# A change to a kernel

A Trainium2 kernel in raw Bass. Each change is traced through the code before it is run; then its result is given, and at the end why.

## The inputs

From the reference program:

~~~python
D_MODEL = 1024
BATCH = 1
SEQ = 256
DEPTH = 1
CHUNK = 64
Q_BLOCK = 128
POOL_WINDOWS = (2, 4, 8, 16)
N_POOL_GROUPS = len(POOL_WINDOWS)
POOL_WIDTH = D_MODEL // 2
POOL_GROUP = POOL_WIDTH // N_POOL_GROUPS
N_HEADS = 4
HEAD_DIM = D_MODEL // 16
V_HEAD_DIM = 2 * HEAD_DIM
QK_WIDTH = N_HEADS * 2 * HEAD_DIM
ATTN_WIDTH = N_HEADS * V_HEAD_DIM
ROT_DIM = HEAD_DIM // 4
ROPE_THETA = 500000.0
N_BRANCHES = 2
IN_WIDTH = POOL_WIDTH + 2 * QK_WIDTH + ATTN_WIDTH + N_BRANCHES * D_MODEL
N_EXPERTS = 32
TOP_K = 4
D_EXPERT = D_MODEL
SWIGLU_LIMIT = 7.0
SWIGLU_ALPHA = 1.702
NORM_EPS = 1e-6
kernel_name = "hybrid_pool_diffattn_moe_block"
_drawn_inputs = setup_inputs
def setup_inputs(seed: int = 0) -> dict:
    key = jax.random.key(seed)
    ks = jax.random.split(key, 26)
    f32 = jnp.float32
    nrm = lambda k, shape, sc: jax.random.normal(k, shape, f32) * sc
    L, D, E, F = DEPTH, D_MODEL, N_EXPERTS, D_EXPERT
    return {
        "x": nrm(ks[0], (BATCH, SEQ, D), 1.0),
        "mix_norm_g": 1.0 + nrm(ks[1], (L, D), 0.05),
        "w_in": nrm(ks[2], (L, D, IN_WIDTH), D ** -0.5),
        "b_branch_gate": nrm(ks[3], (L, N_BRANCHES * D), 0.02),
        "pool_w": nrm(ks[4], (L, N_POOL_GROUPS, POOL_GROUP, POOL_GROUP), POOL_GROUP ** -0.5),
        "pool_scale": 1.0 + nrm(ks[5], (L, POOL_WIDTH), 0.1),
        "pool_up": nrm(ks[6], (L, POOL_WIDTH, D), POOL_WIDTH ** -0.5),
        "q_norm_g": 1.0 + nrm(ks[7], (L, HEAD_DIM), 0.05),
        "k_norm_g": 1.0 + nrm(ks[8], (L, HEAD_DIM), 0.05),
        "lambda_q1": nrm(ks[9], (L, HEAD_DIM), 0.1),
        "lambda_k1": nrm(ks[10], (L, HEAD_DIM), 0.1),
        "lambda_q2": nrm(ks[11], (L, HEAD_DIM), 0.1),
        "lambda_k2": nrm(ks[12], (L, HEAD_DIM), 0.1),
        "subln_g": 1.0 + nrm(ks[13], (L, V_HEAD_DIM), 0.05),
        "attn_up": nrm(ks[14], (L, ATTN_WIDTH, D), ATTN_WIDTH ** -0.5),
        "w_out": nrm(ks[15], (L, D, D), D ** -0.5),
        "ffn_norm_g": 1.0 + nrm(ks[16], (L, D), 0.05),
        "router_w": nrm(ks[17], (L, D, E), D ** -0.5),
        "router_b": nrm(ks[18], (L, E), 0.01),
        "exp_w_gate": nrm(ks[19], (L, E, D, F), D ** -0.5),
        "exp_b_gate": nrm(ks[20], (L, E, F), 0.02),
        "exp_w_up": nrm(ks[21], (L, E, D, F), D ** -0.5),
        "exp_b_up": nrm(ks[22], (L, E, F), 0.02),
        "exp_w_down": nrm(ks[23], (L, E, F, D), F ** -0.5),
        "exp_b_down": nrm(ks[24], (L, E, D), 0.02),
    }
def setup_inputs(seed=0):
    import zlib
    import numpy as np
    out = dict(_drawn_inputs(seed))
    spreads = {}
    factors = {'b_branch_gate': 3.16,
     'lambda_k1': 5.419,
     'exp_b_gate': 7.054,
     'exp_b_up': 8.0,
     'exp_b_down': 6.691}
    for name, (base, spread) in spreads.items():
        noise = np.random.default_rng([zlib.crc32(name.encode()), seed]).standard_normal(out[name].shape)
        drawn = base * np.exp(spread * noise) if base else spread * noise
        out[name] = __import__('jax').numpy.asarray(drawn.astype(out[name].dtype))
    for name, factor in factors.items():
        out[name] = (out[name] * factor).astype(out[name].dtype)
    return out
~~~

## The kernel

This version passes the check below. Parts that the changes do not touch are left out, as marked.

~~~python
from contextlib import ExitStack
import numpy as np
import concourse.bass as bass
from concourse import mybir
ALU = mybir.AluOpType
ACT = mybir.ActivationFunctionType
AX = mybir.AxisListType
F32 = mybir.dt.float32
F32R = mybir.dt.float32r
BF16 = mybir.dt.bfloat16
I32 = mybir.dt.int32
P = 128
D = 1024
S = 256
NT = S // P
NC = D // P
HEADS, HD, VD = 4, 64, 128
# ... lines 18 to 23 left out
E = 32
# ... lines 25 to 27 left out
LIMIT, ALPHA = 7.0, 1.702
# ... lines 29 to 31 left out
HALF = 512
SLOTS = 8
PIECE = NC * HALF
BLOCK = 64
ROUNDS = S // BLOCK
UNROLL = 5
STEPS = E // UNROLL
PIECES_PER_EXPERT = 6
MATRICES = 3
HOLDS = 5
HOLD = 2 * PIECE
ARENA = HOLD + 10896
C_IDENT, C_TRI, C_ONES, C_IOTA, C_INV, C_COS, C_SIN, C_MINUS, C_WIDTH = 0, 128, 256, 384, 448, 512, 528, 544, 545
R_MIXG, R_BGATE, R_PSCALE, R_SUBLN, R_FFNG, R_ROWS = 0, 32, 48, 52, 53, 61
def shape_constants():
# ... lines 47 to 50 left out
    c[:, C_IOTA:C_IOTA + BLOCK] = np.arange(BLOCK)
# ... lines 52 to 55 left out
    ang = np.arange(S, dtype=np.float32)[:, None] * inv[None, :]
# ... lines 57 to 60 left out
def build(nc, A, consts, out):
    with ExitStack() as ctx:
        def sb(name, shape, dt=F32):
            return ctx.enter_context(nc.sbuf_tensor(name, shape, dt))
        def sem(name):
            return ctx.enter_context(nc.semaphore(name))
        ps = ctx.enter_context(nc.psum_tensor("ps", [P, 8, HALF], F32))
# ... lines 68 to 77 left out
        ident = con[:, C_IDENT:C_IDENT + P]
        ones_f = con[:, C_ONES:C_ONES + P]
        iota = con[:, C_IOTA:C_IOTA + BLOCK]
        taken = [0]
        def part(n):
            at = taken[0]
            taken[0] += n
            assert taken[0] <= ARENA, taken[0]
            return arena[:, at:at + n]
        def rounded(at, n):
            return arena_r[:, at:at + n]
# ... lines 89 to 93 left out
        uT = part(NG * (S + PAD)).rearrange("p (g s) -> p g s", g=NG)
        places["p"] = taken[0]
        pT = part(NG * S).rearrange("p (g s) -> p g s", g=NG)
        sums = part(2 * (S + PAD)).rearrange("p (b s) -> p b s", b=2)
        prob = part(2 * 2 * S).rearrange("p (b m s) -> p b m s", b=2, m=2)
        diff = part(2 * S).rearrange("p (b s) -> p b s", b=2)
        diffT = part(2 * S).rearrange("p (b s) -> p b s", b=2)
# ... lines 101 to 113 left out
        hT = part(NC * S).rearrange("p (c s) -> p c s", c=NC)
        places["q"] = taken[0]
        qT = part(HEADS * S).rearrange("p (h s) -> p h s", h=HEADS)
        places["k"] = taken[0]
        kT = part(HEADS * S).rearrange("p (h s) -> p h s", h=HEADS)
        places["gate"] = taken[0]
        gate = part(2 * NC * S).rearrange("p (c s) -> p c s", c=2 * NC)
# ... lines 121 to 126 left out
        part_logit = part(S)
        of_expert = part(2 * E).rearrange("p (h e) -> p h e", h=2)
        def pair(hi, lo, chunks):
            return tuple(rounded(a, chunks * S).rearrange("p (c s) -> p c s", c=chunks) for a in (hi, lo))
        o_split = pair(places["q"], places["k"], HEADS)
        y_split = pair(places["u"], places["p"], NG)
        m_split = pair(places["gate"], places["gate"] + NC * S, NC)
        h_normed = gate[:, 0:NC, :]
        filler = rounded(places["gate"], P + HALF)
        junk = gate[:, NC:, :].rearrange("p (t c) s -> p t (c s)", t=NT)
        taken[0] = places["hT"]
        bias_raw = part(3 * HALF).rearrange("p (k n) -> p k n", k=3)
        bias_rows = rounded(places["hT"], 3 * HALF).rearrange("p (k n) -> p k n", k=3)
        bias_first = rounded(places["q"], 3 * HALF).rearrange("p (k n) -> p k n", k=3)
        h_in_flat = part(HALF)
        h_in = h_in_flat.rearrange("p (c h s) -> p c h s", c=4, h=2)
        junk2 = h_in_flat
        assert taken[0] == places["q"]
        x2T = part(NC * S).rearrange("p (c s) -> p c s", c=NC)
        taken[0] = places["q"]
        h_got = part(HALF)
        act_flat = part(HALF)
        actT = part(NC * BLOCK).rearrange("p (c h s) -> p c h s", c=4, h=2)
        y_e = part(HALF)
# ... lines 151 to 156 stand in the diff
        pickw = part(NT * 2 * BLOCK).rearrange("p (t h s) -> p t h s", t=NT, h=2)
        places["expert"] = taken[0]
        part(2 * P)
        next_e = rounded(places["expert"], P).rearrange("p (h s) -> p h s", h=2)
        this_e = rounded(places["expert"] + P, P).rearrange("p (h s) -> p h s", h=2)
        rank_tab = part(NT * ROUNDS * E).rearrange("p (t n) -> p t n", t=NT)
        comb_tab = part(NT * ROUNDS * E).rearrange("p (t n) -> p t n", t=NT)
        pickT = part(S)
        assert taken[0] <= places["x"]
        taken[0] = places["x"]
        g1 = part(HALF)
        sig = part(HALF)
        gs = part(HALF)
        u1 = part(HALF)
# ... lines 171 to 208 left out
        rows = [(R_MIXG, A["mix_norm_g"].rearrange("l (c p) -> (l c) p", p=P)),
                (R_BGATE, A["b_branch_gate"].rearrange("l (c p) -> (l c) p", p=P)),
                (R_PSCALE, A["pool_scale"].rearrange("l (c p) -> (l c) p", p=P)),
                (R_SUBLN, A["subln_g"]),
                (R_FFNG, A["ffn_norm_g"].rearrange("l (c p) -> (l c) p", p=P))]
        PARAMS = len(params)
# ... lines 215 to 223 stand in the diff
        x_in = [sem(f"x_in{t}") for t in range(NT)]
        x_again = sem("x_again")
        con_in = sem("con_in")
        rows_in = sem("rows_in")
        mix_in = sem("mix_in")
        q_in = [sem(f"q_in{q}") for q in range(3)]
# ... lines 230 to 302 left out
        pick_ready = sem("pick_ready")
        first_pick = sem("first_pick")
        gathered = sem("gathered")
        h_in_ready = sem("h_in_ready")
        g_ready = sem("g_ready")
        sig_ready = sem("sig_ready")
        act_ready = sem("act_ready")
        pick_T = sem("pick_T")
        pickT_ready = sem("pickT_ready")
        expert_step = sem("expert_step")
        hg_ready = sem("hg_ready")
        h_turned = sem("h_turned")
        act_T = sem("act_T")
        actT_ready = sem("actT_ready")
        y_ready = sem("y_ready")
# ... lines 318 to 320 left out
        scattered = sem("scattered")
# ... lines 322 to 328 left out
        def cut(w, half):
            return w[:, :, HALF * half:HALF * (half + 1)]
# ... lines 331 to 357 left out
        def hold(k):
            if k == 0:
                return hold_front.rearrange("p (h x) -> p h x", h=2)
            return ring[:, 2 * (k - 1):2 * k, :]
        def hold_chunks(k):
            return hold(k).rearrange("p h (c n) -> p h c n", c=4)
# ... lines 364 to 377 stand in the diff
            return ap[:, PIECE // PARTS * q:PIECE // PARTS * (q + 1)]
        units = [(t, h) for t in range(NT) for h in range(HEADS)]
        STEPS_ATT = len(units) + 2
        strips = ([("qkv", i) for i in range(6)] + [("u", g) for g in range(NG)]
                  + [("gate", c) for c in range(NC - 1)] + [("group", i) for i in range(2)] + [("gate", NC - 1)]
                  + [("pup", c) for c in range(NC)] + [("gate", NC + c) for c in range(NC)]
# ... lines 384 to 395 left out
                    GA_P + 1: ("gate", 7), PUP_P: ("pup", NC - 1), GB_P: ("gate", 11), GB_P + 1: ("gate", 15),
                    AUP_P: ("aup", NC - 1)}
            if n in last:
                strip_wait(eng, last[n])
            else:
                eng.wait_ge(wo_done, wo_count(1, n - WO_P))
# ... lines 402 to 408 stand in the diff
                    first_half, both_halves = 2 * (n - HOLDS) + 1, 2 * (n - HOLDS) + 2
                    sp.wait_ge(piece_done, of_round + (first_half if halved(n) else both_halves))
                elif not isinstance(r, int):
                    sp.wait_ge(piece_done, r * (E * PIECES_PER_EXPERT))
                elif n == 0:
# ... lines 414 to 423 stand in the diff
                    return
                by_half = "e (h p c) n -> p e h c n" if m == 2 else "e (p h c) n -> p e h c n"
                src = A[name][0].rearrange(by_half, p=P, h=2)[:, bass.ds(expert, 1)].rearrange("p e h c n -> p h (e c n)")
# ... lines 427 to 436 stand in the diff
                    load_matrix(r, 0, n)
                with sp.Fori(1, STEPS) as step:
                    for n in range(PASS):
                        load_matrix(r, step * UNROLL, n)
                for n in range(PASS * STEPS, MATRICES * E):
                    load_matrix(r, 0, n)
            sp.dma_start(xt[:, 0, :], A["x"][0, 0:P, :]).then_inc(x_in[0], 16)
            r0, src = rows[0]
            sp.dma_start(prow[r0:r0 + src.shape[0], :], src).then_inc(mix_in, 16)
            sp.dma_start(xt[:, 1, :], A["x"][0, P:S, :]).then_inc(x_in[1], 16)
# ... lines 447 to 449 left out
            for n, src in enumerate(front):
# ... lines 451 to 457 left out
                sp.dma_start(front_slot(n, wide=src.shape[1] == 4), src).then_inc(slot_in[n % LAND], 16)
                if n == PUP_P + LAND:
                    for k, name in enumerate(("exp_b_gate", "exp_b_up", "exp_b_down")):
                        for row in range(4):
                            half = row // 2
                            sp.dma_start(bias_raw[E * row:E * (row + 1), k, :],
                                         A[name][0][:, HALF * half:HALF * (half + 1)]).then_inc(bias_in, 16)
# ... lines 465 to 468 left out
            for n in range(HOLDS):
# ... lines 470 to 472 left out
            rounds = sp.value_load(rounds_i[0:1, 0:1], min_val=1, max_val=ROUNDS)
            with sp.If(rounds > 1):
                with sp.Fori(1, rounds) as r:
                    for n in range(HOLDS):
                        load_matrix(r, 0, n)
                    load_round(r)
            for i, (t, half) in enumerate(((0, 0), (0, 1), (1, 1))):
                part_cols = slice(HALF * half, HALF * (half + 1))
# ... lines 481 to 487 left out
        def _(pe):
            mm, tr = nc.tensor.matmul, nc.tensor.transpose
# ... lines 490 to 495 left out
            def mm3(dst, a, b, start, stop):
                mm(dst, a[0], b[1], start=start, stop=False)
                mm(dst, a[1], b[0], start=False, stop=False)
                return mm(dst, a[0], b[0], start=False, stop=stop)
            def both(ops, *at):
                return tuple(ap[at] for ap in ops)
# ... lines 502 to 506 left out
            for _ in range(8):
                mm(ps[:, 7, :], filler[:, 0:P], filler[:, P:P + HALF], start=True, stop=True)
            pe.wait_ge(con_in, 16)
            pe.wait_ge(mix_in, 16)
            tr(ps[:, 6, 0:NC], prow[0:NC, :], ident[0:NC, 0:NC]).then_inc(cols_T, 1)
            for t in range(NT):
                pe.wait_ge(x_in[t], 16)
                for q in range(2):
                    for c in range(4):
                        last = tr(ps[:, 2 + 2 * t + q, P * c:P * (c + 1)],
                                  xt[:, t, P * (4 * q + c):P * (4 * q + c + 1)], ident)
                    last.then_inc(h_T, 1)
            def spread_norm():
                pe.wait_ge(rows_in, 16 * 4)
                tr(ps[:, 1, R_BGATE:R_ROWS], prow[R_BGATE:R_ROWS, :],
                   ident[R_BGATE:R_ROWS, R_BGATE:R_ROWS]).then_inc(cols_T, 1)
                pe.wait_ge(diag_ready, NT)
                for k in range(NT):
                    last = mm(ps[:, 7, P * k:P * (k + 1)], ones_f, diag[:, k, :], start=True, stop=True)
# ... lines 526 to 531 left out
            for i, piece in enumerate((Q_P, K_P, V_P)):
                for t in range(NT):
# ... lines 534 to 538 left out
                    elif piece == K_P and t == 0:
                        pe.wait_ge(h_hi, 4)
                        pe.wait_ge(h_lo, 4)
                    for c in range(NC):
                        if piece == Q_P:
# ... lines 544 to 549 left out
                            last = mm(strip_bank(s), hT[:, c, tokens], front_slot(piece)[:, c, :],
# ... lines 551 to 557 left out
            for w in range(2):
                pe.wait_ge(qk_ready, NT * (w + 1))
                for t in range(NT):
                    for h in range(HEADS):
                        last = tr(ps[:, 4 + 2 * w + t, P * h:P * (h + 1)], qk_tok[:, w, t, P * h:P * (h + 1)], ident)
# ... lines 563 to 590 left out
            for step in range(STEPS_ATT):
                if step < len(units):
# ... lines 593 to 600 left out
                    for m in range(2):
                        b = 4 + 2 * (step % 2) + m
                        rows = slice(HD * m, HD * (m + 1))
                        mm(ps[:, b, 0:keys], qT[rows, h, P * t:P * (t + 1)], kT[rows, h, 0:keys],
                           start=True, stop=True)
                    for m in range(2):
                        b = 4 + 2 * (step % 2) + m
                        last = mm(ps[:, b, keys - CHUNK:keys], mask_q[:], mask_k[:],
                                  start=False, stop=True, skip_group_check=True)
# ... lines 610 to 613 left out
                if 1 <= step <= len(units):
# ... lines 615 to 618 left out
                    for kc in range(t + 1):
                        last = tr(ps[:, 2, P * kc:P * (kc + 1)], diff[:, (step - 1) % 2, P * kc:P * (kc + 1)], ident)
                    last.then_inc(diff_T, 1)
                if step >= 2:
# ... lines 623 to 629 left out
                    for kc in range(t + 1):
                        last = mm(ps[:, 3, VD * h:VD * (h + 1)], diffT[:, step % 2, P * kc:P * (kc + 1)],
                                  vtok[:, kc, VD * h:VD * (h + 1)], start=(kc == 0), stop=(kc == t))
                    last.then_inc(o_done, 1)
            def up(kind, piece, src):
                for m in range(NC):
                    strip_start((kind, m))
                    for k in range(4):
                        if m == 0:
                            split_wait(piece, k)
                        last = mm3(strip_bank((kind, m))[:, 0:S],
                                   both(split_slot(piece, wide=True), ALL, k, slice(P * m, P * (m + 1))),
                                   both(src, ALL, k), start=(k == 0), stop=(k == 3))
# ... lines 643 to 649 left out
            for t in range(NT):
                pe.wait_ge(o_normed, t + 1)
                for h in range(HEADS):
                    last = tr(ps[:, 2 + t, P * h:P * (h + 1)], otok[:, t, VD * h:VD * (h + 1)], ident)
# ... lines 654 to 659 left out
            def early_logits():
                pe.wait_ge(rw_ready, 1)
                pe.wait_ge(x2T_even, 2)
                for c in range(4):
                    last = mm(ps[E * c:E * (c + 1), 4, 0:S], rw[:, c, :], x2T[:, c, :], start=True, stop=True)
# ... lines 665 to 677 left out
            def turn_half(t, q):
                pe.wait_ge(x2_ready, wo_count(t, q))
                for c in range(4):
                    last = tr(ps[:, 2 * t + q, P * c:P * (c + 1)],
                              xt[:, t, P * (4 * q + c):P * (4 * q + c + 1)], ident)
                last.then_inc(x2_T, 1)
            def token_logits(t, q):
                for c in range(4 * q, 4 * q + 4):
                    last = mm(ps[:, 5 + t, 0:E], x2T[:, c, P * t:P * (t + 1)], rw[:, c, :],
                              start=False, stop=(c == NC - 1))
                return last
            def keep_clock(n, bank):
                pe.wait_ge(bias_ready, 1)
                for _ in range(n):
                    mm(ps[:, bank, :], bias_rows[:, 0, 0:P], bias_rows[:, 1, :], start=True, stop=True)
            def start_from_residual(t, half):
                mm(ps[:, 2 * t + half, :], ident, xt[:, t, HALF * half:HALF * (half + 1)], start=True, stop=True)
# ... lines 695 to 702 left out
            for t in range(NT):
                mm(ps[:, 5 + t, 0:E], part_logit[:, P * t:P * (t + 1)], four_rows, start=True, stop=False)
# ... lines 705 to 715 left out
            mm(ps[:, 5, 0:E], tri, chosen[:, 0, :], start=True, stop=True)
            mm(ps[:, 5, E:2 * E], ones, chosen[:, 0, :], start=True, stop=False)
            mm(ps[:, 5, E:2 * E], tri, chosen[:, 1, :], start=False, stop=True).then_inc(rank_done, 1)
            for t in range(NT):
                last = mm(ps[0:1, 7, 0:E], ones[:, 0:1], chosen[:, t, :], start=(t == 0), stop=(t == NT - 1))
# ... lines 721 to 723 left out
            def gather():
                for t in range(NT):
                    for half in range(2):
                        last = mm(ps[BLOCK * half:BLOCK * (half + 1), 6, :], pick[:, t, :],
                                  h2[:, t, HALF * half:HALF * (half + 1)], start=(t == 0), stop=(t == NT - 1))
                last.then_inc(gathered, 1)
            def turn(bank, src):
# ... lines 731 to 809 stand in the diff
            start_from_residual(1, 1)
            pe.wait_ge(pick_ready, 1)
            pe.wait_ge(hg_ready, 1)
            turn(6, h_got).then_inc(h_turned, 1)
            pe.wait_ge(rounds_ready, 1)
            rounds = pe.value_load(rounds_i[0:1, 0:1], min_val=1, max_val=ROUNDS)
# ... lines 816 to 821 stand in the diff
                    turn(6, h_got).then_inc(h_turned, 1)
# ... lines 823 to 829 stand in the diff
            act.dma_start(con[:], consts).then_inc(con_in, 16)
            for r0, src in rows[1:]:
                act.dma_start(prow[r0:r0 + src.shape[0], :], src).then_inc(rows_in, 16)
            act.dma_start(gain[:], A["ffn_norm_g"].rearrange("l (p h c) -> p (l h) c", h=2, p=P)).then_inc(gain_in, 16)
            act.wait_ge(zero_col, 1)
            fn(scrap[:, 1:2], scrap[:, 0:1], ACT.Sqrt)
            for t in range(NT):
                act.wait_ge(x_in[t], 16)
                fn(junk[:, t, :], xt[:, t, :], ACT.Square, accum_out=ss[:, t:t + 1]).then_inc(x_sq, 1)
                act.wait_ge(x_var, t + 1)
                fn(rstd[:, t:t + 1], var[:, t:t + 1], ACT.Sqrt).then_inc(x_std, 1)
            def hi_part(n, q):
# ... lines 842 to 847 left out
                nc.scalar.copy(quarter(hi, q), quarter(ring[:, seat[n % LAND], :], q)).then_inc(w_hi, 1)
# ... lines 849 to 851 left out
            for t in range(NT):
                for q in range(2):
                    act.wait_ge(normed_T, 2 * t + q + 1)
                    place = (slice(None), slice(4 * q, 4 * q + 4), slice(P * t, P * (t + 1)))
                    nc.scalar.copy(h_split[0][place], h_normed[place]).then_inc(h_hi, 1)
            hi_parts(K_P)
            for i in range(4):
                w, t = divmod(i, NT)
# ... lines 860 to 865 left out
                nc.scalar.copy(qk_tok[:, w, t, :], strip_bank(s))
                if i >= 2:
                    act.wait_ge(qk_var, i - 1)
                strip_release(fn(squares[:, i % 2, :], strip_bank(s), ACT.Square), s)
                act.wait_ge(qk_var, i + 1)
                fn(qrs[:, i, :], qrs[:, i, :], ACT.Sqrt).then_inc(qk_std, 1)
            hi_parts(U_P)
            for t in range(NT):
                s = ("qkv", 4 + t)
                strip_wait(act, s)
                strip_release(nc.scalar.copy(vtok[:, t, :], strip_bank(s)), s)
# ... lines 877 to 879 left out
            fn(lam2, lam2, ACT.Exp).then_inc(lam_exp, 1)
            for t in range(NT):
                act.wait_ge(qk_T, t + 1)
                nc.scalar.copy(qT[:, :, P * t:P * (t + 1)],
                               ps[:, 4 + t, :].rearrange("p (h s) -> p h s", h=HEADS)).then_inc(q_moved, 1)
            def u_copy(g):
                s = ("u", g)
                strip_wait(act, s)
                strip_release(nc.scalar.copy(uT[:, g, PAD:], strip_bank(s)[:, 0:S]), s)
            def gate_tanh(c):
                s = ("gate", c)
                strip_wait(act, s)
                strip_release(fn(gate[:, c, :], strip_bank(s)[:, 0:S], ACT.Tanh, bias=hgate[:, c:c + 1], scale=0.5), s)
            def group_hi():
                for i in range(2):
# ... lines 895 to 898 left out
                    for g in range(2):
                        last = fn(y_split[0][:, 2 * i + g, :], strip_bank(s)[:, S * g:S * (g + 1)], ACT.Copy,
                                  scale=phalf[:, 2 * i + g:2 * i + g + 1])
# ... lines 902 to 907 left out
            def head_squares(t):
                act.wait_ge(o_done, HEADS * (t + 1))
                if t == 0:
                    nc.scalar.copy(otok[:, t, :], ps[:, 3, :])
                fn(junk[:, t, 0:HALF], ps[:, 3, :], ACT.Square).then_inc(o_ready, 1)
            for step in range(STEPS_ATT):
                b = step % 2
                if step < len(units):
# ... lines 916 to 918 left out
                    for m in range(2):
                        fn(prob[:, b, m, 0:keys], ps[:, 4 + 2 * b + m, 0:keys], ACT.Exp, bias=mx[:, b, m:m + 1],
# ... lines 921 to 924 left out
                if 1 <= step <= len(units):
                    t, h = units[step - 1]
                    act.wait_ge(diff_T, step)
                    nc.scalar.copy(diffT[:, (step - 1) % 2, 0:P * (t + 1)], ps[:, 2, 0:P * (t + 1)]).then_inc(diffT_ready, 1)
# ... lines 929 to 935 left out
            fn(ors, ors, ACT.Sqrt).then_inc(o_std, 1)
# ... lines 937 to 940 left out
            for t in range(NT):
                act.wait_ge(o_T, t + 1)
                fn(o_split[0][:, :, P * t:P * (t + 1)], ps[:, 2 + t, :].rearrange("p (h s) -> p h s", h=HEADS), ACT.Copy,
                   scale=subln8).then_inc(o_hi, 1)
# ... lines 945 to 948 left out
            for m in range(NC):
                act.wait_ge(merged, m + 1)
                nc.scalar.copy(m_split[0][:, m, :], gate[:, NC + m, :]).then_inc(m_hi, 1)
            act.wait_ge(bias_in, 16 * 12)
            nc.scalar.copy(bias_first, bias_raw).then_inc(bias_hi, 1)
            def squares2(t, half):
# ... lines 955 to 957 left out
                fn(junk2, xt[:, t, HALF * half:HALF * (half + 1)], ACT.Square,
                   accum_out=ss2[:, t, half:half + 1]).then_inc(x2_sq, 1)
            def root2(t):
                act.wait_ge(x2_var, t + 1)
                act.wait_ge(x2_sq, wo_count(t, 1))
                fn(rstd[:, t:t + 1], ss2[:, t, 1:2], ACT.Sqrt, scale=1.0 / D, bias=ss[:, t:t + 1]).then_inc(x2_std, 1)
            def normed(t):
                for half in range(2):
                    fn(h2[:, t, HALF * half:HALF * (half + 1)].rearrange("q (c p) -> q p c", c=4),
                       xt[:, t, :].rearrange("q (p h c) -> q p h c", h=2, c=4)[:, :, half, :], ACT.Copy,
                       scale=rstd[:, t:t + 1]).then_inc(h2_ready, 1)
# ... lines 969 to 973 left out
            nc.scalar.copy(part_logit, ps[:, 4, 0:S]).then_inc(part_moved, 1)
            act.wait_ge(x2_T, 3)
            nc.scalar.copy(x2T[:, 4:8, 0:P], ps[:, 1, :].rearrange("p (c s) -> p c s", c=4)).then_inc(x2T_odd, 1)
# ... lines 977 to 982 left out
            for t in range(NT):
                fn(expo[:, t, :], logit[:, t, :], ACT.Exp, bias=negtop[:, t:t + 1]).then_inc(top_exp, 1)
            act.wait_ge(gathered, 1)
            nc.scalar.copy(h_got, ps[:, 6, :]).then_inc(hg_ready, 1)
            act.wait_ge(rounds_ready, 1)
            rounds = act.value_load(rounds_i[0:1, 0:1], min_val=1, max_val=ROUNDS)
# ... lines 989 to 1017 stand in the diff
                    act.wait_ge(gathered, r * E + 1)
                    nc.scalar.copy(h_got, ps[:, 6, :]).then_inc(hg_ready, 1)
                    experts(r)
            for t in range(NT):
                act.wait_ge(scattered, 2 * t + 1)
                nc.scalar.copy(y_out[:, t, 0:HALF], ps[:, 2 * t, :]).then_inc(act_out_ready, 1)
            act.wait_ge(act_out_ready, NT)
            act.dma_start(out[0, P:S, 0:HALF], y_out[:, 1, 0:HALF]).then_inc(out_done, 16)
        @block.gpsimd
        def _(pool):
# ... lines 1028 to 1043 left out
            for g in range(NG):
                strip_read(pool, ("u", g))
                cur = uT[:, g, :]
                for k in range(g + 1):
                    lo, shift = (2 << k) - 1, 1 << k
                    nxt = sums[:, k % 2, :]
                    own(gp.tensor_tensor(nxt[:, lo:], cur[:, lo:], cur[:, lo - shift:S + PAD - shift], ALU.add))
# ... lines 1051 to 1060 left out
            gp.memset(y_e, 0.0).then_inc(y_ready, 1)
            pool.wait_ge(y_ready, 1)
            gp.memset(pickT, 0.0).then_inc(pickT_ready, 1)
        @block.vector
        def _(dve):
# ... lines 1066 to 1089 left out
            for t in range(NT):
                v.tensor_scalar(diag[:, t, :], ident, rstd[:, t:t + 1], None, ALU.mult).then_inc(diag_ready, 1)
# ... lines 1092 to 1125 left out
            for i in range(4):
                w, t = divmod(i, NT)
# ... lines 1128 to 1202 left out
            for m in range(NC):
# ... lines 1204 to 1206 left out
                strip_release(v.scalar_tensor_tensor(out=gate[:, m, :], in0=gate[:, m, :], scalar=1.0,
                                                     in1=strip_bank(s)[:, 0:S], op0=ALU.add, op1=ALU.mult), s)
# ... lines 1209 to 1221 left out
            for m in range(NC):
# ... lines 1223 to 1225 left out
                strip_release(v.scalar_tensor_tensor(out=gate[:, NC + m, :], in0=gate[:, NC + m, :], scalar=1.0,
                                                     in1=strip_bank(s)[:, 0:S], op0=ALU.add, op1=ALU.mult), s)
# ... lines 1228 to 1231 left out
            v.scalar_tensor_tensor(out=bias_rows, in0=bias_first.bitcast(F32), scalar=con[:, C_MINUS:C_MINUS + 1],
                                   in1=bias_raw, op0=ALU.mult, op1=ALU.add).then_inc(bias_ready, 1)
            by_row = ident.rearrange("p (h q e) -> p h q e", h=2, q=2)
            v.tensor_reduce(four_rows, ident.rearrange("p (g e) -> p e g", g=4), AX.X, ALU.add)
# ... lines 1236 to 1238 left out
            def residual(t, half):
                dve.wait_ge(wo_done, wo_count(t, half))
                z = xt[:, t, HALF * half:HALF * (half + 1)]
# ... lines 1242 to 1252 left out
            def normed(t):
                for half in range(2):
                    v.tensor_scalar(h2[:, t, HALF * half:HALF * (half + 1)].rearrange("q (c p) -> q p c", c=4),
# ... lines 1256 to 1265 left out
            v.tensor_copy(x2T[:, 4:8, P:S], ps[:, 3, :].rearrange("p (c s) -> p c s", c=4)).then_inc(x2T_last, 1)
# ... lines 1267 to 1285 left out
            def rank_block(r):
                return v.tensor_scalar(rank_tab[:, :, E * r:E * (r + 1)], ranks, -1.0 - BLOCK * r, None, ALU.add)
            own(rank_block(0))
            def select(n):
                for t in range(NT):
                    last = v.tensor_scalar(pick[:, t, :], iota, rank_tab[:, t, bass.ds(n, 1)], None, ALU.is_equal)
                return last
            def weigh(n):
                for t in range(NT):
                    v.tensor_scalar(pickw[:, t], wide(iota, [P, 2, BLOCK], 1), rank_tab[:, t, bass.ds(n, 1)],
                                    comb_tab[:, t, bass.ds(n, 1)], ALU.is_equal, ALU.mult)
            def name_expert(tile, n):
                return v.tensor_copy(tile, of_expert[:, :, bass.ds(n, 1)].broadcast_to([P, 2, BLOCK]))
            select(0).then_inc(first_pick, 1)
            name_expert(next_e, 0).then_inc(pick_ready, 1)
# ... lines 1301 to 1305 left out
            own(v.tensor_scalar(cnt2[:, 0:1], cnt, float(BLOCK), 1.0, ALU.is_gt, ALU.add))
            own(v.scalar_tensor_tensor(out=cnt2[:, 1:2], in0=cnt, scalar=2.0 * BLOCK, in1=cnt2[:, 0:1],
                                       op0=ALU.is_gt, op1=ALU.add))
            v.scalar_tensor_tensor(out=rounds_i[:], in0=cnt, scalar=3.0 * BLOCK, in1=cnt2[:, 1:2],
# ... lines 1310 to 1317 left out
            def gathered_in():
                v.tensor_tensor(h_in, ps[:, 6, :].rearrange("p (c h s) -> p c h s", c=4, h=2),
                                wide(gain[:].rearrange("p h c -> p c h"), [P, 4, 2, BLOCK], 3),
                                ALU.mult).then_inc(h_in_ready, 1)
            dve.wait_ge(gain_in, 16)
            dve.wait_ge(h_turned, 1)
            gathered_in()
            dve.wait_ge(rounds_ready, 1)
            rounds = dve.value_load(rounds_i[0:1, 0:1], min_val=1, max_val=ROUNDS)
# ... lines 1327 to 1361 stand in the diff
                    gathered_in()
                    experts(r)
            for t in range(NT):
                dve.wait_ge(scattered, 2 * t + 2)
                v.tensor_copy(y_out[:, t, HALF:D], ps[:, 2 * t + 1, :]).then_inc(dve_out_ready, 1)
_INS = ["x", "mix_norm_g", "w_in", "b_branch_gate", "pool_w", "pool_scale", "pool_up", "q_norm_g", "k_norm_g",
        "lambda_q1", "lambda_k1", "lambda_q2", "lambda_k2", "subln_g", "attn_up", "w_out", "ffn_norm_g",
        "router_w", "router_b", "exp_w_gate", "exp_b_gate", "exp_w_up", "exp_b_up", "exp_w_down", "exp_b_down"]
def kernel(**inputs):
# ... lines 1371 to 1380 left out
    out = nc.dram_tensor("out", (1, S, D), F32, kind="ExternalOutput").ap()
# ... lines 1382 to 1384 left out
~~~

## The check

Each version is built for the chip and then run in the instruction-level simulator with its race detector on. The run must end, and the outputs must be finite and agree with the reference within bounds. A version can fail by a data race, a semaphore race, a deadlock, NaN or inf, wrong values, a read of memory that it has not written, or a refusal by the build. The simulator fills memory that was never written with NaN and refuses most reads of bytes that still belong to an earlier tile. The race detector takes semaphore waits and drains, with what follows from them, as order. Queue order serves between TensorE's matmuls and transposes, except in the row-tile case below; on another engine it does not order a compute instruction's write after an earlier compute instruction's read, whatever the distance. It also counts as data races, when nothing orders them, two engines on one PSUM bank and 32-partition quadrant, reads included; two matmuls from different row tiles of one tiling mode into one bank and quadrant; and two Pool instructions in which different Q7 cores both read or both write the same 16 partitions, the cores being counted from each operand's start partition. A wait on an engine's compute instruction covers its earlier compute instructions. Most reads of SBUF or PSUM bytes last written under another tensor's name are refused, padding included.

## Change 1, to the kernel above

~~~diff
--- before.py
+++ after.py
@@ -151,6 +151,9 @@
         left, expo, logit, combf, ranks = [act_flat[:, NT * E * i:NT * E * (i + 1)].rearrange("p (t e) -> p t e", t=NT)
                                            for i in range(5)]
         act_out = act_flat
+        last_y = act_flat
+        last_actT = h_got.rearrange("p (c h s) -> p c h s", c=4, h=2)
+        last_pickT = part_logit
         assert taken[0] == places["gate"]
         h2 = part(NT * D).rearrange("p (t d) -> p t d", t=NT)
         pick = part(NT * BLOCK).rearrange("p (t s) -> p t s", t=NT)
@@ -215,9 +218,8 @@
         slot_in = [sem(f"slot_in{i}") for i in range(SLOTS)]
         matrix_in = [sem(f"matrix_in{k}") for k in range(HOLDS)]
         lower_in = [sem(f"lower_in{k}") for k in range(HOLDS)]
-        tail_gate = [sem(f"tail_gate{i}") for i in range(2)]
-        tail_up = [sem(f"tail_up{i}") for i in range(3)]
-        tail_down = [sem(f"tail_down{i}") for i in range(2)]
+        tail_before = [sem(f"tail_before{i}") for i in range(2)]
+        tail_last = [sem(f"tail_last{i}") for i in range(3)]
         bias_read = sem("bias_read")
         piece_done = sem("piece_done")
         zero_col = sem("zero_col")
@@ -364,14 +366,20 @@
         def landings(k):
             return MATRICES * E // HOLDS + (1 if k < MATRICES * E % HOLDS else 0)
         PASS = MATRICES * UNROLL
+        PAIR = MATRICES * (E - 2)
+        GATE30, UP30, GATE31, UP31, DOWN30, DOWN31 = range(PAIR, PAIR + 6)
+        TAIL = {DOWN30: ((0, 2), (2, 4)), DOWN31: ((0, 2), (2, 3), (3, 4))}
         def halved(n):
-            return n % MATRICES == 2 or n % PASS == 6
+            return matrix(n)[1] == 2 or n < PAIR and n % PASS == 6
         def lowers(k, end):
-            return len([n for n in range(k, end, HOLDS) if halved(n) and n < MATRICES * (E - 1)])
+            return len([n for n in range(k, end, HOLDS) if halved(n) and n not in TAIL])
+        def matrix(n):
+            if n < PAIR:
+                return divmod(n, MATRICES)
+            return ((E - 2, 0), (E - 2, 1), (E - 1, 0), (E - 1, 1), (E - 2, 2), (E - 1, 2))[n - PAIR]
         h_split = tuple(ring_r[seat[H_SLOT]][:, NC * S * i:NC * S * (i + 1)].rearrange("p (c s) -> p c s", c=NC)
                         for i in range(2))
         PARTS = 4
-        TAIL_PARTS = (((0, 2), (2, 4)), ((0, 2), (2, 3), (3, 4)), ((0, 2), (2, 4)))
         def lo_count(n, q):
             return PARTS * SPLIT.index(n) + q + 1
         def quarter(ap, q):
@@ -402,7 +410,8 @@
         @block.sync
         def _(sp):
             def load_matrix(r, base, n):
-                k, m = n % HOLDS, n % MATRICES
+                k = n % HOLDS
+                in_pass, m = matrix(n)
                 of_round = r * (E * PIECES_PER_EXPERT) + base * PIECES_PER_EXPERT
                 at_start = isinstance(base, int) and n < HOLDS
                 if not at_start:
@@ -414,10 +423,9 @@
                     sp.wait_ge(o_T, NT)
                 else:
                     front_piece_free(sp, LEFT_BY[n])
-                expert = base + n // MATRICES
-                last = n // MATRICES == E - 1
+                expert = base + in_pass
                 name = ("exp_w_gate", "exp_w_up", "exp_w_down")[m]
-                if not halved(n) and not last:
+                if not halved(n):
                     src = A[name][0].rearrange("e (p r) n -> p e (r n)", p=P)[:, bass.ds(expert, 1), :]
                     sp.dma_start(hold(k).rearrange("p h x -> p (h x)"),
                                  src.rearrange("p e x -> p (e x)")).then_inc(matrix_in[k], 16)
@@ -427,10 +435,10 @@
                 sp.dma_start(hold(k)[:, 0, :], src[:, 0, :]).then_inc(matrix_in[k], 16)
                 if halved(n) and not at_start:
                     sp.wait_ge(piece_done, of_round + both_halves)
-                if not last:
+                if n not in TAIL:
                     sp.dma_start(hold(k)[:, 1, :], src[:, 1, :]).then_inc(lower_in[k], 16)
                     return
-                for signal, (c0, c1) in zip((tail_gate, tail_up, tail_down)[m], TAIL_PARTS[m]):
+                for signal, (c0, c1) in zip(tail_before if n == DOWN30 else tail_last, TAIL[n]):
                     sp.dma_start(hold(k)[:, 1, D * c0:D * c1], src[:, 1, D * c0:D * c1]).then_inc(signal, 16)
             def load_round(r):
                 for n in range(HOLDS, PASS):
@@ -731,79 +739,90 @@
                 for c in range(4):
                     last = tr(ps[:, bank, P * c:P * (c + 1)], src[:, P * c:P * (c + 1)], ident)
                 return last
-            def scatter(signal=None):
+            def scatter(y, weights, signal=None):
                 for t in range(NT):
                     for half in range(2):
                         rows = slice(BLOCK * half, BLOCK * (half + 1))
-                        last = mm(ps[:, 2 * t + half, :], pickT[rows, P * t:P * (t + 1)], y_e[rows, :],
+                        last = mm(ps[:, 2 * t + half, :], weights[rows, P * t:P * (t + 1)], y[rows, :],
                                   start=False, stop=True, skip_group_check=True)
                         if signal:
                             last.then_inc(signal, 1)
-            def expert(r, step, j):
-                base = step * UNROLL
-                done = r * E + base
-                final = j == E - 1
-                def product(k, bank, src):
-                    n = MATRICES * j + k // 2
-                    at = n % HOLDS
-                    m = k // 2
-                    if k % 2 == 0:
+            def product(r, step, n, bank, src):
+                at = n % HOLDS
+                for half in range(2):
+                    if half == 0:
                         pe.wait_ge(matrix_in[at], r * (16 * landings(at)) + step * (16 * PASS // HOLDS)
                                    + 16 * (n // HOLDS + 1))
-                    elif halved(n) and not final:
+                    elif halved(n) and n not in TAIL:
                         pe.wait_ge(lower_in[at], r * (16 * lowers(at, MATRICES * E)) + step * (16 * lowers(at, PASS))
                                    + 16 * lowers(at, n + 1))
                     for c in range(4):
-                        if final and k % 2 == 1:
-                            for landed, (c0, _c1) in zip((tail_gate, tail_up, tail_down)[m], TAIL_PARTS[m]):
+                        if half == 1 and n in TAIL:
+                            for landed, (c0, _c1) in zip(tail_before if n == DOWN30 else tail_last, TAIL[n]):
                                 if c == c0:
                                     pe.wait_ge(landed, r * 16 + 16)
-                        for half in range(2):
-                            last = mm(ps[BLOCK * half:BLOCK * (half + 1), bank, :], src[:, c, k % 2, :],
-                                      hold_chunks(at)[:, k % 2, c, HALF * half:HALF * (half + 1)],
-                                      start=False, stop=(k % 2 == 1 and c == 3), skip_group_check=True)
+                        for to in range(2):
+                            last = mm(ps[BLOCK * to:BLOCK * (to + 1), bank, :], src[:, c, half, :],
+                                      hold_chunks(at)[:, half, c, HALF * to:HALF * (to + 1)],
+                                      start=False, stop=(half == 1 and c == 3), skip_group_check=True)
                     last.then_inc(piece_done, 1)
-                def biases(k, bank):
-                    named = this_e if k == 2 else next_e
-                    mm(ps[:, bank, :], named.rearrange("p h s -> p (h s)"), bias_rows[:, k, :],
-                       start=True, stop=False, skip_group_check=True)
-                def turn_weights(bank):
-                    for t in range(NT):
-                        last = tr(ps[:, bank, P * t:P * (t + 1)], pickw[:, t].rearrange("p h s -> p (h s)"), ident)
-                    last.then_inc(pick_T, 1)
-                pe.wait_ge(h_in_ready, done + (j + 1))
-                biases(0, 4)
-                product(0, 4, h_in)
-                product(1, 4, h_in)
-                pe.wait_ge(y_ready, done + (j + 1))
-                pe.wait_ge(pickT_ready, done + (j + 1))
-                scatter()
-                biases(1, 5)
-                product(2, 5, h_in)
-                product(3, 5, h_in)
-                if final:
-                    pe.wait_ge(expert_step, done * 2 + (2 * j + 1))
-                    turn_weights(6)
-                    pe.wait_ge(act_ready, done + (j + 1))
-                    turn(7, act_out).then_inc(act_T, 1)
-                else:
-                    pe.wait_ge(pick_ready, done + (j + 2))
-                    gather()
-                    pe.wait_ge(act_ready, done + (j + 1))
-                    turn(7, act_out).then_inc(act_T, 1)
-                    turn_weights(5)
-                    pe.wait_ge(hg_ready, done + (j + 2))
-                    turn(6, h_got).then_inc(h_turned, 1)
-                pe.wait_ge(actT_ready, done + (j + 1))
-                biases(2, 7)
-                product(4, 7, actT)
-                product(5, 7, actT)
+            def biases(k, bank, named):
+                mm(ps[:, bank, :], named.rearrange("p h s -> p (h s)"), bias_rows[:, k, :],
+                   start=True, stop=False, skip_group_check=True)
+            def turn_weights(bank):
+                for t in range(NT):
+                    last = tr(ps[:, bank, P * t:P * (t + 1)], pickw[:, t].rearrange("p h s -> p (h s)"), ident)
+                last.then_inc(pick_T, 1)
+            def gate_and_up(r, step, n, i):
+                pe.wait_ge(h_in_ready, i + 1)
+                biases(0, 4, next_e)
+                product(r, step, n, 4, h_in)
+                pe.wait_ge(y_ready, i + 1)
+                pe.wait_ge(pickT_ready, i + 1)
+                scatter(y_e, pickT)
+                biases(1, 5, next_e)
+                product(r, step, n + 1, 5, h_in)
+            def turns(i):
+                pe.wait_ge(pick_ready, i + 2)
+                gather()
+                pe.wait_ge(act_ready, i + 1)
+                turn(7, act_out).then_inc(act_T, 1)
+                turn_weights(5)
+                pe.wait_ge(hg_ready, i + 2)
+                turn(6, h_got).then_inc(h_turned, 1)
+            def expert(r, step, j):
+                i = r * E + step * UNROLL + j
+                gate_and_up(r, step, MATRICES * j, i)
+                turns(i)
+                pe.wait_ge(actT_ready, i + 1)
+                biases(2, 7, this_e)
+                product(r, step, MATRICES * j + 2, 7, actT)
+            def last_pair(r):
+                i = r * E + E - 2
+                gate_and_up(r, 0, GATE30, i)
+                turns(i)
+                pe.wait_ge(h_in_ready, i + 2)
+                biases(0, 4, next_e)
+                product(r, 0, GATE31, 4, h_in)
+                pe.wait_ge(pickT_ready, i + 2)
+                biases(1, 5, next_e)
+                product(r, 0, UP31, 5, h_in)
+                pe.wait_ge(actT_ready, i + 1)
+                biases(2, 7, this_e)
+                pe.wait_ge(act_ready, i + 2)
+                turn(6, act_out).then_inc(act_T, 1)
+                turn_weights(5)
+                product(r, 0, DOWN30, 7, actT)
+                biases(2, 4, next_e)
+                pe.wait_ge(y_ready, i + 2)
+                scatter(y_e, pickT)
+                pe.wait_ge(actT_ready, i + 2)
+                product(r, 0, DOWN31, 4, last_actT)
             def experts(r):
                 with pe.Fori(0, STEPS) as step:
                     for j in range(UNROLL):
                         expert(r, step, j)
-                for j in range(UNROLL * STEPS, E):
-                    expert(r, 0, j)
+                last_pair(r)
             pe.wait_ge(first_pick, 1)
             pe.wait_ge(h2_ready, 2 * NT)
             gather()
@@ -816,6 +835,9 @@
             experts(0)
             with pe.If(rounds > 1):
                 with pe.Fori(1, rounds) as r:
+                    pe.wait_ge(pickT_ready, r * E + 1)
+                    pe.wait_ge(y_ready, r * E + 1)
+                    scatter(last_y, last_pickT)
                     pe.wait_ge(pick_ready, r * E + 1)
                     gather()
                     pe.wait_ge(hg_ready, r * E + 1)
@@ -823,7 +845,7 @@
                     experts(r)
             pe.wait_ge(pickT_ready, rounds * E + 1)
             pe.wait_ge(y_ready, rounds * E + 1)
-            scatter(signal=scattered)
+            scatter(last_y, last_pickT, signal=scattered)
         @block.scalar
         def _(act):
             fn = nc.scalar.activation
@@ -989,29 +1011,42 @@
             def expert(r, step, j):
                 base = step * UNROLL
                 done = r * E + base
-                final = j == E - 1
-                def pick_weights(bank):
-                    act.wait_ge(pick_T, done + (j + 1))
-                    nc.scalar.copy(pickT, ps[:, bank, 0:S]).then_inc(pickT_ready, 1)
                 act.wait_ge(g_ready, done + (j + 1))
                 fn(sig, g1, ACT.Sigmoid, scale=ALPHA).then_inc(sig_ready, 1)
-                if final:
-                    pick_weights(6)
-                else:
-                    act.wait_ge(gathered, done + (j + 2))
-                    nc.scalar.copy(h_got, ps[:, 6, :]).then_inc(hg_ready, 1)
+                act.wait_ge(gathered, done + (j + 2))
+                nc.scalar.copy(h_got, ps[:, 6, :]).then_inc(hg_ready, 1)
                 act.wait_ge(act_T, done + (j + 1))
                 nc.scalar.copy(actT.rearrange("p c h s -> p (c h s)"), ps[:, 7, :]).then_inc(actT_ready, 1)
-                if not final:
-                    pick_weights(5)
+                act.wait_ge(pick_T, done + (j + 1))
+                nc.scalar.copy(pickT, ps[:, 5, 0:S]).then_inc(pickT_ready, 1)
                 act.wait_ge(piece_done, done * PIECES_PER_EXPERT + (PIECES_PER_EXPERT * j + 6))
                 nc.scalar.copy(y_e, ps[:, 7, :]).then_inc(y_ready, 1)
+            def last_pair(r):
+                i = r * E + E - 2
+                pieces = r * (E * PIECES_PER_EXPERT)
+                act.wait_ge(g_ready, i + 1)
+                fn(sig, g1, ACT.Sigmoid, scale=ALPHA).then_inc(sig_ready, 1)
+                act.wait_ge(gathered, i + 2)
+                nc.scalar.copy(h_got, ps[:, 6, :]).then_inc(hg_ready, 1)
+                act.wait_ge(act_T, i + 1)
+                nc.scalar.copy(actT.rearrange("p c h s -> p (c h s)"), ps[:, 7, :]).then_inc(actT_ready, 1)
+                act.wait_ge(pick_T, i + 1)
+                nc.scalar.copy(pickT, ps[:, 5, 0:S]).then_inc(pickT_ready, 1)
+                act.wait_ge(g_ready, i + 2)
+                fn(sig, g1, ACT.Sigmoid, scale=ALPHA).then_inc(sig_ready, 1)
+                act.wait_ge(act_T, i + 2)
+                nc.scalar.copy(last_actT.rearrange("p c h s -> p (c h s)"), ps[:, 6, :]).then_inc(actT_ready, 1)
+                act.wait_ge(pick_T, i + 2)
+                nc.scalar.copy(last_pickT, ps[:, 5, 0:S]).then_inc(pickT_ready, 1)
+                act.wait_ge(piece_done, pieces + 2 * (DOWN30 + 1))
+                nc.scalar.copy(y_e, ps[:, 7, :]).then_inc(y_ready, 1)
+                act.wait_ge(piece_done, pieces + 2 * (DOWN31 + 1))
+                nc.scalar.copy(last_y, ps[:, 4, :]).then_inc(y_ready, 1)
             def experts(r):
                 with act.Fori(0, STEPS) as step:
                     for j in range(UNROLL):
                         expert(r, step, j)
-                for j in range(UNROLL * STEPS, E):
-                    expert(r, 0, j)
+                last_pair(r)
             experts(0)
             with act.If(rounds > 1):
                 with act.Fori(1, rounds) as r:
@@ -1327,35 +1362,57 @@
             def expert(r, step, j):
                 base = step * UNROLL
                 done = r * E + base
-                final = j == E - 1
                 dve.wait_ge(piece_done, done * PIECES_PER_EXPERT + (PIECES_PER_EXPERT * j + 2))
                 v.tensor_scalar(g1, ps[:, 4, :], LIMIT, None, ALU.min).then_inc(g_ready, 1)
                 weigh(done + j)
                 name_expert(this_e, base + j)
-                if not final:
-                    select(done + (j + 1)).then_inc(pick_ready, 1)
+                select(done + (j + 1)).then_inc(pick_ready, 1)
                 dve.wait_ge(sig_ready, done + (j + 1))
                 v.tensor_tensor(gs, g1, sig, ALU.mult).then_inc(expert_step, 1)
                 dve.wait_ge(piece_done, done * PIECES_PER_EXPERT + (PIECES_PER_EXPERT * j + 4))
+                swiglu(done * 2 + (2 * j + 2))
+                name_expert(next_e, base + (j + 1))
+                dve.wait_ge(h_turned, done + (j + 2))
+                gathered_in()
+            def swiglu(steps_done):
                 v.tensor_scalar(u1, ps[:, 5, :], LIMIT, -LIMIT, ALU.min, ALU.max).then_inc(expert_step, 1)
-                dve.wait_ge(expert_step, done * 2 + (2 * j + 2))
+                dve.wait_ge(expert_step, steps_done)
                 v.scalar_tensor_tensor(out=act_out.rearrange("q (c p) -> q p c", c=4),
                                        in0=u1.rearrange("q (p c) -> q p c", c=4), scalar=1.0,
                                        in1=gs.rearrange("q (p c) -> q p c", c=4), op0=ALU.add,
                                        op1=ALU.mult).then_inc(act_ready, 1)
-                if not final:
-                    name_expert(next_e, base + (j + 1))
-                    dve.wait_ge(h_turned, done + (j + 2))
-                    gathered_in()
+            def last_pair(r):
+                i = r * E + E - 2
+                pieces = r * (E * PIECES_PER_EXPERT)
+                dve.wait_ge(piece_done, pieces + 2 * (GATE30 + 1))
+                v.tensor_scalar(g1, ps[:, 4, :], LIMIT, None, ALU.min).then_inc(g_ready, 1)
+                weigh(i)
+                name_expert(this_e, E - 2)
+                select(i + 1).then_inc(pick_ready, 1)
+                dve.wait_ge(sig_ready, i + 1)
+                v.tensor_tensor(gs, g1, sig, ALU.mult).then_inc(expert_step, 1)
+                dve.wait_ge(piece_done, pieces + 2 * (UP30 + 1))
+                swiglu(i * 2 + 2)
+                name_expert(next_e, E - 1)
+                dve.wait_ge(h_turned, i + 2)
+                gathered_in()
+                dve.wait_ge(piece_done, pieces + 2 * (GATE31 + 1))
+                v.tensor_scalar(g1, ps[:, 4, :], LIMIT, None, ALU.min).then_inc(g_ready, 1)
+                weigh(i + 1)
+                dve.wait_ge(sig_ready, i + 2)
+                v.tensor_tensor(gs, g1, sig, ALU.mult).then_inc(expert_step, 1)
+                dve.wait_ge(piece_done, pieces + 2 * (UP31 + 1))
+                swiglu(i * 2 + 4)
+                dve.wait_ge(piece_done, pieces + 2 * (DOWN31 + 1))
             def experts(r):
                 with dve.Fori(0, STEPS) as step:
                     for j in range(UNROLL):
                         expert(r, step, j)
-                for j in range(UNROLL * STEPS, E):
-                    expert(r, 0, j)
+                last_pair(r)
             experts(0)
             with dve.If(rounds > 1):
                 with dve.Fori(1, rounds) as r:
+                    v.memset(y_e, 0.0)
                     select(r * E).then_inc(pick_ready, 1)
                     name_expert(next_e, 0)
                     dve.wait_ge(h_turned, r * E + 1)
~~~

### Trace

1. The hunks, in order.
 - Names: `last_y = act_flat`, `last_actT` over `h_got`, `last_pickT = part_logit`.
 - Seven tail semaphores become `tail_before` (2) and `tail_last` (3).
 - `matrix(n)`, `TAIL`, `halved` and `lowers` reorder matrices 90 to 95.
 - SP `load_matrix` takes expert and kind from `matrix(n)`.
 - PE: `scatter` gets operands, `product` covers both halves, and `last_pair` replaces experts 30 and 31 on banks 4 to 7. An extra scatter opens each later round.
 - ACT and DVE get their own `last_pair`, and DVE gets `v.memset(y_e, 0.0)` per later round.

2. Matrix numbering. PASS = 15 and STEPS = 6, so the loop covers n up to 89. `PAIR` = 90, and 90 to 95 are gate30, up30, gate31, up31, down30, down31, in holds 0, 1, 2, 3, 4, 0. PE calls `product` in exactly that order. `last.then_inc(piece_done, 1)` sits inside `for half`, giving 2 per matrix and 192 per round, so SP's `2 * (n - HOLDS) + 2` still names the hold's former user. For n = 95 the former user is 90: values 181, then 182.

3. Do the landing counts still agree? In one pass the halved n are 2, 5, 6, 8, 11, 14, so `lowers(k, 15)` is 1, 2, 1, 1, 1 for holds 0 to 4. Of 90 to 95 only 94 and 95 are halved and both are in `TAIL`, so `lowers(k, 96)` is six times the pass value. Gate31 and up31 now arrive whole on `matrix_in`, and `product` then asks for no lower count. `landings(0)` = 20 matches n = 95: 16 * (95 // 5 + 1) = 320. The tail waits of `r * 16 + 16` match one transfer per part and round, each part on its own semaphore. Closed.

4. Weight layout. Whole loads put row `p*8 + r` at half r // 4, chunk r % 4. The down form `e (h p c) n` is chosen by `m == 2`, which `matrix` gives for 94 and 95. These match `h_in` and the `actT` pair as before.

5. Semaphore counts for r = 0, i = 30.
 - `gate_and_up` waits `y_ready` and `pickT_ready` 31: the Pool's 1 plus 30 experts. It scatters expert 29.
 - `turns` waits `pick_ready` 32 and `hg_ready` 32, both fed by expert 30's DVE and ACT lines.
 - ACT makes `y_ready` 32 after 190 pieces (`DOWN30`) and 33 after 192.
 - DVE uses 182, 184, 186, 188 for gate30, up30, gate31, up31.
 - `expert_step` reaches 62 and 64, which `swiglu(i * 2 + 2)` and `swiglu(i * 2 + 4)` await.

6. Can the four engines block each other? PE's GATE31 needs `h_in_ready` 32, which DVE posts after `h_turned` 32, posted by PE earlier. UP31 needs `pickT_ready` 32, which ACT posts after `pick_T` 31. PE then needs `act_ready` 32: DVE posts it after UP31 and `sig_ready` 32, which ACT posts after the second `g_ready`, ahead of its `act_T` 32 wait. Next, `y_ready` 32 depends only on DOWN30, and `actT_ready` 32 on the turn already issued. SP's load of 95 needs only 182. No cycle.

7. Banks in the pair.
 - Bank 4: GATE31's bias follows `h_in_ready` 32, after DVE read gate30. `biases(2, 4, next_e)` follows `act_ready` 32, after the g1 read for expert 31.
 - Bank 5: UP31's bias follows ACT's pickT copy through `pickT_ready` 32. The second `turn_weights(5)` follows `act_ready` 32, after the u1 read.
 - Bank 6: `turn(6, act_out)` follows `gathered_in` through `h_in_ready` 32.
 - Bank 7: its bias follows `actT_ready` 31.
 Each bias has `start=True`; the intervening scatter and turns use other banks, so the accumulations in 7 and 4 stay intact. In `scatter` each bank still receives one row tile only.

8. Bytes behind the new names. `last_actT` overwrites `h_got` after `act_T` 32, and PE's read of `h_got` preceded that turn. `last_y` overwrites `act_flat` after piece 192, long past `turn(6, act_out)`. `part_logit` was last read by the router matmuls, far earlier on PE. The lines placing `y_out` and those after `u1` are left out; the printed lines show no live reuse of `part_logit`. All three are written full width by ACT before use: DOWN31 waits `actT_ready` 32, and the final scatter waits both counts at `rounds * E + 1` = 33.

9. Does a DVE or ACT queue order stand in for a wait? `gs` and `u1` of expert 31 overwrite what expert 30's `scalar_tensor_tensor` read. DVE waits `h_turned` 32, which PE posts after waiting `act_ready` 31, so a semaphore orders them. `g1` is rewritten after DVE's own wait on `expert_step` 62, covering the gs read, and after `sig_ready` 31 for ACT's read. `sig` is rewritten after `g_ready` 32, posted behind the gs read. `pickw` for 31 follows `h_turned` 32, issued after `turn_weights`. `next_e` is renamed after UP30's piece and `this_e` stays expert 30 until DOWN30's bias; down31 reads `next_e` = 31. The suspected write-after-read holes are all covered.

10. Later rounds, r = 1. PE waits 33 and 33, then scatters `last_y`. Expert 0 then scatters `y_e` and `pickT` again, which would add expert 30 twice unless `y_e` is zero. The memset has no increment of its own. However, DVE ended on piece 192, after PE's scatter of `y_e`, which had waited on ACT's write; and the following `select(...).then_inc(pick_ready, 1)` takes the count to 33, which PE waits before expert 0. A wait on a later DVE instruction covers the memset. `name_expert(next_e, 0)` also follows piece 192, hence down31's bias. DVE's next write of `act_flat` waits an up piece issued after the `last_y` scatter. ACT's next write of `h_got` waits `gathered` 33, after DOWN31.

11. Operand legality: ACT and DVE touch PSUM and SBUF, and matmul operands come from SBUF into PSUM, as the Trainium skill's page "PSUM — Partial Sum Buffer" requires. Shapes agree: `h_got` and `act_flat` hold 512, `part_logit` 256. No arena growth, and two fewer semaphores.

12. Weighing: no fault was found on any schedule. The riskiest new access is the reuse of `y_e` across rounds, closed by the memset between the piece 192 wait and `pick_ready`. Next comes `turn(6, act_out)`, closed by `pe.wait_ge(act_ready, i + 2)`. What remains is the unseen placement around `part_logit` and `y_out`. The forecast is that the version passes.

Verdict before the run: it passes the check (chance of passing: 90 in 100).

### Result

The version passed the check. It also gave the right result on a Trainium2 chip.

## Why change 1 passed

A near version failed with a data race:

~~~text
PsumBankConflict: PSUM bank conflict (core 0): Activation READ(ps) and the earlier DVE READ(ps) both use PSUM bank 4, partitions 0-31, and nothing orders them: the earlier instruction is DVE instruction #581 and engine Activation is only synchronized with DVE instructions through #580.
Prior Instruction I-4531 : DVE TensorCopy wait:S[piece_done]>=192 out=[dt.float32@arena_set+11008:[[19088, 128], [1, 256]]] in=[dt.float32@ps_set+2304:[[4096, 128], [1, 256]]]  update:S[y_rest]++1
Current Instruction I-3520 : ACT TensorCopy wait:S[piece_done]>=192 out=[dt.float32@arena_set+10752:[[19088, 128], [1, 256]]] in=[dt.float32@ps_set+2048:[[4096, 128], [1, 256]]]  update:S[y_ready]++1
~~~

From that version to this one:

~~~diff
--- before.py
+++ after.py
@@ -221,6 +221,4 @@
         tail_before = [sem(f"tail_before{i}") for i in range(2)]
         tail_last = [sem(f"tail_last{i}") for i in range(3)]
-        y_rest = sem("y_rest")
-        y_cleared = sem("y_cleared")
         bias_read = sem("bias_read")
         piece_done = sem("piece_done")
@@ -840,5 +838,4 @@
                     pe.wait_ge(pickT_ready, r * E + 1)
                     pe.wait_ge(y_ready, r * E + 1)
-                    pe.wait_ge(y_rest, r)
                     scatter(last_y, last_pickT)
                     pe.wait_ge(pick_ready, r * E + 1)
@@ -846,9 +843,7 @@
                     pe.wait_ge(hg_ready, r * E + 1)
                     turn(6, h_got).then_inc(h_turned, 1)
-                    pe.wait_ge(y_cleared, r)
                     experts(r)
             pe.wait_ge(pickT_ready, rounds * E + 1)
             pe.wait_ge(y_ready, rounds * E + 1)
-            pe.wait_ge(y_rest, rounds)
             scatter(last_y, last_pickT, signal=scattered)
         @block.scalar
@@ -1047,5 +1042,5 @@
                 nc.scalar.copy(y_e, ps[:, 7, :]).then_inc(y_ready, 1)
                 act.wait_ge(piece_done, pieces + 2 * (DOWN31 + 1))
-                nc.scalar.copy(last_y[:, 0:S], ps[:, 4, 0:S]).then_inc(y_ready, 1)
+                nc.scalar.copy(last_y, ps[:, 4, :]).then_inc(y_ready, 1)
             def experts(r):
                 with act.Fori(0, STEPS) as step:
@@ -1410,5 +1405,4 @@
                 swiglu(i * 2 + 4)
                 dve.wait_ge(piece_done, pieces + 2 * (DOWN31 + 1))
-                v.tensor_copy(last_y[:, S:], ps[:, 4, S:HALF]).then_inc(y_rest, 1)
             def experts(r):
                 with dve.Fori(0, STEPS) as step:
@@ -1419,5 +1413,5 @@
             with dve.If(rounds > 1):
                 with dve.Fori(1, rounds) as r:
-                    v.memset(y_e, 0.0).then_inc(y_cleared, 1)
+                    v.memset(y_e, 0.0)
                     select(r * E).then_inc(pick_ready, 1)
                     name_expert(next_e, 0)
~~~

The tightest place is the end of the pair, where DOWN31 accumulates in bank 4, the bank that DVE reads for `g1`. Two lines keep it right. On PE, `pe.wait_ge(act_ready, i + 2)` stands before `biases(2, 4, next_e)`, so DVE's last bank 4 read is over before the bank is rewritten. On ACT, after 192 pieces, the single copy `nc.scalar.copy(last_y, ps[:, 4, :])` drains the whole bank, so no second engine touches it then.

The near version split that copy. ACT took `ps[:, 4, 0:S]` and DVE took `ps[:, 4, S:HALF]`. In the message the two reads start at 2048 and 2304, both inside bank 4 (4 × 512 = 2048). Both wait only for `piece_done` >= 192, so nothing orders one against the other, and the message says ACT is synchronized with DVE only through #580, while the read is #581. The columns differ, but the rule goes by bank and 32-partition quadrant, reads included. The check states it, the message applies it, and the Trainium skill's PSUM page measured ScalarE and VectorE reads colliding even at disjoint columns. No chip run of the near version is shown.

This version's DVE ends the pair on the bare wait for piece 192 and reads nothing there.

The trace in hindsight. Step 7 decided it: bank 4 is rewritten only after `act_ready` 32, behind DVE's read, and step 5's 192 pieces then admit ACT alone. Step 7 did not list ACT's final bank 4 read, and step 12 ranked the `y_e` reuse as riskiest, whereas the near version broke at bank 4. The recounts hold: 190 and 192 pieces, `expert_step` 62 and 64, `landings(0)` 20. Step 8's doubt over `part_logit` and `y_out` rested on left-out lines; the pass settles it for the path run. Whether these inputs enter the rounds of step 10 is not printed; its reasoning stands on the code.

To carry over. When the drain of a PSUM bank is added or split, check that every engine reading that bank in the same 32-partition quadrant is ordered against the others, even for disjoint columns and even when all accesses are reads.
